# A change to a kernel

A Trainium2 kernel in Tile. Each change is traced through the code before it is run; then its result is given, and at the end why.

## The inputs

From the reference program:

~~~python
D_MODEL = 1024
BATCH = 1
SEQ = 512
DEPTH = 1
FOX_HEADS = 8
FOX_HEAD_DIM = 64
FOX_WIDTH = FOX_HEADS * FOX_HEAD_DIM
Q_BLOCK = 128
SSD_HEADS = 8
SSD_HEAD_DIM = 64
SSD_WIDTH = SSD_HEADS * SSD_HEAD_DIM
SSD_GROUPS = 2
SSD_STATE = 64
SSD_CONV = 4
SSD_CHUNK = 128
SSD_CONV_DIM = SSD_WIDTH + 2 * SSD_GROUPS * SSD_STATE
S5_GROUP = 16
S5_WIDTH = 512
S5_GROUPS = S5_WIDTH // S5_GROUP
S5_STATE = 64
D_FF = 2816
FFN_CONV = 3
N_BRANCH = 3
BRANCH_WIDTH = 512
ALPHA = (2 * DEPTH) ** 0.25
BETA = (8 * DEPTH) ** -0.25
LN_EPS = 1e-5
RMS_EPS = 1e-5
D_IN_PROJ = 3 * FOX_WIDTH + FOX_HEADS + SSD_WIDTH + SSD_CONV_DIM + SSD_HEADS + S5_WIDTH + N_BRANCH * D_MODEL
kernel_name = "fox_ssd_s5_gated_hybrid_deepnorm"
_first_inputs = setup_inputs
_narrow_inputs = setup_inputs
~~~

The reference program's inputs, by name, type and shape:

~~~text
x: float32 [1, 512, 1024]
w_in: float32 [1, 1024, 6416]
fox_f_bias: float32 [1, 8]
ssd_conv_w: float32 [1, 4, 768]
ssd_conv_b: float32 [1, 768]
ssd_dt_bias: float32 [1, 8]
ssd_a_log: float32 [1, 8]
ssd_d: float32 [1, 8]
ssd_norm_w: float32 [1, 512]
s5_a_re: float32 [1, 32, 64]
s5_a_im: float32 [1, 32, 64]
s5_b_re: float32 [1, 32, 64, 16]
s5_b_im: float32 [1, 32, 64, 16]
s5_c_re: float32 [1, 32, 16, 64]
s5_c_im: float32 [1, 32, 16, 64]
s5_log_step: float32 [1, 32]
s5_d: float32 [1, 512]
s5_w_glu: float32 [1, 512, 512]
s5_b_glu: float32 [1, 512]
w_branch: float32 [1, 3, 512, 1024]
b_gate: float32 [1, 3, 1024]
w_out: float32 [1, 1024, 1024]
ln1_g: float32 [1, 1024]
ln1_b: float32 [1, 1024]
ffn_w_up: float32 [1, 1024, 5632]
ffn_conv_w: float32 [1, 3, 5632]
ffn_conv_b: float32 [1, 5632]
ffn_w_down: float32 [1, 2816, 1024]
ln2_g: float32 [1, 1024]
ln2_b: float32 [1, 1024]
~~~

## The kernel

This version passes the check below. Parts that the changes do not touch are left out, as marked.

~~~python
from contextlib import ExitStack
import numpy as np
import concourse.bass as bass
import concourse.tile as tile
from concourse import mybir
from concourse._compat import with_exitstack
F32 = mybir.dt.float32
F32R = mybir.dt.float32r
I32 = mybir.dt.int32
AF = mybir.ActivationFunctionType
ALU = mybir.AluOpType
AX = mybir.AxisListType
P = 128
L = 512
D = 1024
KT = D // P
NB = L // P
H = 8
DFF = 2816
NF = DFF // P
ALPHA = 2.0 ** 0.25
EPS = 1e-5
BIG = 1e30
# ... lines 24 to 37 left out
for _n, _w in [("b_gate", 24), ("ssd_w", 24), ("ssd_b", 6), ("norm_w", 4), ("b_glu", 4),
               ("ln1_g", 8), ("ln1_b", 8), ("ffn_w", 132), ("ffn_b", 44),
               ("a_re", 16), ("a_im", 16), ("log_step", 16), ("a_log", 8), ("ssd_d", 8)]:
# ... lines 41 to 62 stand in the diff
        self.prefetch(self.used + 1 + self.ahead)
        self.used += 1
        return self.out[self.used - 1]
@with_exitstack
def hybrid_trunk_kernel(ctx: ExitStack, tc: tile.TileContext, a, out, taps=None):
    nc = tc.nc
    pe, dve, act, pool, sp = nc.tensor, nc.vector, nc.scalar, nc.gpsimd, nc.sync
    def tap(name, ap):
        if taps is not None and name in taps:
            sp.dma_start(out=taps[name], in_=ap)
    const = ctx.enter_context(tc.tile_pool(name="const", bufs=1))
    rawp = ctx.enter_context(tc.tile_pool(name="rawp", bufs=2))
    ringp = ctx.enter_context(tc.tile_pool(name="ringp", bufs=4))
# ... lines 76 to 81 stand in the diff
    def ps(shape=(P, 512)):
        return psp.tile(list(shape), F32, name="ps", tag="ps")
    def s2(shape, dt=F32, name="s2"):
# ... lines 85 to 90 stand in the diff
        return tiny.tile(list(shape), F32, name=name, tag=name, bufs=bufs)
    def tt(o, x, y, op, eng=None):
        (eng or dve).tensor_tensor(out=o, in0=x, in1=y, op=op)
    def ts(o, x, s1, op0, s2_=None, op1=None, eng=None):
        if op1 is None:
            (eng or dve).tensor_scalar(out=o, in0=x, scalar1=s1, scalar2=None, op0=op0)
        else:
            (eng or dve).tensor_scalar(out=o, in0=x, scalar1=s1, scalar2=s2_, op0=op0, op1=op1)
    def stt(o, x, s, y, op0, op1):
        dve.scalar_tensor_tensor(out=o, in0=x, scalar=s, in1=y, op0=op0, op1=op1)
    def split(hi, lo, x, scale=None):
        if scale is None:
            act.activation(hi, x, AF.Copy)
            tt(lo, x, hi.bitcast(F32), ALU.subtract)
        else:
            act.activation(hi, x, AF.Copy, scale=scale)
            stt(lo, x, scale, hi.bitcast(F32), ALU.mult, ALU.subtract)
    def mm3(o, w, x, first, last):
        pe.matmul(o, w[0], x[0], start=first, stop=False)
        pe.matmul(o, w[0], x[1], start=False, stop=False)
        pe.matmul(o, w[1], x[0], start=False, stop=last)
    def col(n, i, j=None):
        c0 = COLS[n][0]
        return cols[:, c0 + i:c0 + (i + 1 if j is None else j)]
    def last1(x):
        return x.rearrange("p (a o) -> p a o", o=1)
    plan = [(("u", j), a["w_u"][j]) for j in range(4)]
    plan += [(("xbc", j), a["w_xbc"][j]) for j in range(6)]
    plan += [(("z", j), a["w_z"][j]) for j in range(4)]
    plan += [(("v", j), a["w_v"][j]) for j in range(4)]
    for j in range(4):
        plan += [(("q", j), a["w_q"][j]), (("k", j), a["w_k"][j])]
    GLU_AT = 8
    gates = [(r, j) for j in range(KT) for r in range(3)]
    for n, (r, j) in enumerate(gates):
        if n == GLU_AT:
# ... lines 127 to 142 stand in the diff
    xraw = {}
    def load_x(k):
        xraw[k] = s2([P, L], name="xraw")
        sp.dma_start(out=xraw[k], in_=a["xT"][k])
    load_x(0)
    split(fd[0], fd[1], fdw)
    W.prefetch(1)
    split(xp[0][0], xp[0][1], xraw[0])
    load_x(1)
    split(xp[1][0], xp[1][1], xraw[1])
    load_x(2)
    W.prefetch(2)
# ... lines 155 to 157 left out
    ident = small([P, P], "ident")
    tri = small([P, P], "tri")
    def gemm_T(wid, consume):
        wh, wl = W.get(*wid)
        o = acc()
# ... lines 163 to 183 stand in the diff
        yield
    def fill_first():
        fps = ps([16, L])
        o = [acc() for _ in range(4)]
        for i in range(4):
            wh, wl = W.get("u", i)
            for kk in range(2):
                k = 2 * i + kk
                if k + 2 < KT:
                    split(xp[k + 2][0], xp[k + 2][1], xraw[k + 2])
                if k + 4 < KT:
                    load_x(k + 4)
                if k == 2:
                    sp.dma_start(out=fdc, in_=a["fd_cols"])
                    sp.dma_start(out=cols, in_=a["cols"])
                    sp.dma_start(out=ident, in_=a["ident"])
                mm3(fps, (fd[0][:, k, :], fd[1][:, k, :]), xp[k], k == 0, k == KT - 1)
# ... lines 201 to 207 stand in the diff
        V["fd_y"] = y
# ... lines 209 to 214 stand in the diff
    spl, cumt = small([P, 4, 16], "spl"), small([P, 4, 16], "cumt")
    drc = tc.dram_tile([16, L], F32, name="drc")
    hw = small([P, 30], "hw")
    hbg, hb_gate = small([P, 4], "hbg"), small([P, 24], "hb_gate")
    def fd_task():
        fd_y = V.pop("fd_y")
        y_ps = ps([P, 4, 16])
        for b in range(NB):
            pe.transpose(y_ps[:, b, :], fd_y[:, b * P:(b + 1) * P], ident[0:16, 0:16])
        S64 = [P, 64]
        yk = tmp(S64, "fdyk", 1)
        dve.tensor_copy(yk, y_ps.rearrange("p a b -> p (a b)"))
        e_, s_, s2_, p_ = (tmp(S64, "fd" + c_, 1) for c_ in "espq")
        stt(e_, yk, -1.0, yk, ALU.mult, ALU.max)
        act.activation(e_, e_, AF.Exp, scale=-1.0)
        wd = small([P, 16], "wd")
# ... lines 231 to 237 stand in the diff
        tt(s2_, s_, s_, ALU.mult)
        ts(p_, s2_, LOG1P[7], ALU.mult)
        for c_ in (6, 5, 4, 3, 2, 1):
            stt(p_, p_, LOG1P[c_], s2_, ALU.add, ALU.mult)
        stt(p_, p_, LOG1P[0], s_, ALU.add, ALU.mult)
# ... lines 243 to 249 stand in the diff
        ones = small([16, P], "ones")
        dve.memset(ones, 1.0)
        cum = s2([16, L], name="cum")
        init = None
        for b in range(NB):
            s = slice(b * P, (b + 1) * P)
            if b:
                init = tmp([16, 1], "cini", 4)
# ... lines 258 to 264 stand in the diff
            pe.transpose(ct_ps[:, b, :], cum[:, b * P:(b + 1) * P], ident[0:16, 0:16])
        dve.tensor_copy(cumt, ct_ps)
# ... lines 267 to 273 stand in the diff
        k, r, p, keep = (tmp(S16, "ex" + c_, 1) for c_ in "krpm")
        ki = tiny.tile(S16, I32, name="exi", tag="exi", bufs=1)
        ts(keep, x, EXP_LO, ALU.is_ge)
        ts(r, x, EXP_LO, ALU.max, EXP_HI, ALU.min)
        ts(k, r, LOG2E, ALU.mult, MAGIC, ALU.add)
        ts(k, k, MAGIC, ALU.subtract)
        stt(r, k, -LN2_HI, r, ALU.mult, ALU.add)
        stt(r, k, -LN2_LO, r, ALU.mult, ALU.add)
        ts(p, r, EXP_C[7], ALU.mult)
        for j in (6, 5, 4, 3, 2, 1):
            stt(p, p, EXP_C[j], r, ALU.add, ALU.mult)
        ts(p, p, 1.0, ALU.add)
        ts(k, k, 127.0, ALU.add, 8388608.0, ALU.mult)
        dve.tensor_copy(ki, k)
        tt(p, p, keep, ALU.mult)
# ... lines 289 to 300 left out
    def s5_const():
# ... lines 302 to 313 left out
        are, aim = col("a_re", 0, 16), col("a_im", 0, 16)
        ts(q_["lre"], are, -1e-4, ALU.min)
        exp_acc(q_["st"], col("log_step", 0, 16))
        tt(q_["x"], q_["lre"], q_["st"], ALU.mult)
        tt(q_["th"], aim, q_["st"], ALU.mult)
        ts(q_["k"], q_["th"], INV_TWO_PI, ALU.mult, MAGIC, ALU.add)
        ts(q_["k"], q_["k"], MAGIC, ALU.subtract)
        for c_ in (TWO_PI_HI, TWO_PI_MID, TWO_PI_LO):
            stt(q_["th"], q_["k"], -c_, q_["th"], ALU.mult, ALU.add)
        ts(q_["th"], q_["th"], PI_SAFE, ALU.min, -PI_SAFE, ALU.max)
        act.activation(q_["sn"], q_["th"], AF.Sin)
        act.activation(q_["hs"], q_["th"], AF.Sin, scale=0.5)
# ... lines 326 to 328 left out
        tt(q_["rho"], q_["rho"], q_["rho"], ALU.mult)
        tt(q_["cs"], q_["hs"], q_["hs"], ALU.mult)
# ... lines 331 to 337 stand in the diff
        tt(q_["den"], q_["den"], q_["x"], ALU.add)
        dve.reciprocal(q_["r2"], q_["den"])
# ... lines 340 to 345 left out
        tt(q_["x"], q_["x"], q_["y"], ALU.subtract)
# ... lines 347 to 359 left out
        t1, t2, t3, t4 = (s2([P, 16, 16]) for _ in range(4))
        tt(t1, bpr[:, 0], krb, ALU.mult)
        tt(t2, bpr[:, 1], kib, ALU.mult)
        tt(bb[:, 0], t1, t2, ALU.subtract)
        tt(t3, bpr[:, 1], krb, ALU.mult)
        tt(t4, bpr[:, 0], kib, ALU.mult)
        tt(bb[:, 1], t3, t4, ALU.add)
# ... lines 367 to 373 stand in the diff
        for _ in range(3):
            vr, vi = tmp(S16, "s5ur", 3), tmp(S16, "s5ui", 3)
# ... lines 376 to 383 left out
        while n < 64:
            for v_ in range(2):
# ... lines 386 to 394 left out
                tt(er[:, :, n:2 * n], e4[0][:, 0], e4[0][:, 1], ALU.subtract, pool)
                tt(ei[:, :, n:2 * n], e4[1][:, 0], e4[1][:, 1], ALU.add, pool)
            n *= 2
            if n < 64:
                vr, vi = tmp(S16, "s5ur", 3), tmp(S16, "s5ui", 3)
# ... lines 400 to 406 stand in the diff
        pr = slice(4 * qt, 4 * qt + 4)
        SH = [P, 4, 8, 16]
# ... lines 409 to 412 left out
        im_ = [s2(SH, name="s5I") for _ in range(2)]
# ... lines 414 to 416 left out
        tt(im_[0], t1, t2, ALU.subtract)
        t1, t2 = s2(SH), s2(SH)
# ... lines 419 to 425 stand in the diff
                r = slice(64 * hf, 64 * hf + 64)
                pj = 4 * qt + j
# ... lines 428 to 431 left out
        for hf in range(2):
            act.copy(gsb[:, :, hf, :], g_ps[hf])
        tt(gsb[96:128], gsb[96:128], dsk[96:128, qt].rearrange("p (a b c) -> p a b c", a=4, b=2), ALU.add)
        sp.dma_start(out=drg[0:128, P * qt:P * qt + P], in_=gsb.rearrange("p a b c -> p (a b c)"))
        it = []
        for v_ in range(2):
            tp = ps([P, 4, P])
            for jj in range(2):
                for ri in range(2):
                    pe.transpose(tp[:, 2 * jj + ri, :], im_[ri][:, 2 * v_ + jj].rearrange("p s h -> p (s h)"), ident)
# ... lines 442 to 448 stand in the diff
            sp.dma_start(out=mt, in_=bass.AP(drg.tensor, drg.offset + P * qt + 64 * v_,
                                             [[4 * P, P], [16 * 4 * P, 8], [1, 64]]))
            mts.append(mt)
        om = [s2(SH, name="s5O") for _ in range(2)]
# ... lines 453 to 455 left out
        tt(om[0], t1, t2, ALU.add, pool)
        t1, t2 = s2(SH), s2(SH)
# ... lines 458 to 470 stand in the diff
        dru = tc.dram_tile([P, 512], F32, name="dru%d" % qt)
        sp.dma_start(out=dru, in_=up.rearrange("p s c -> p (s c)"))
        s5u[qt] = dru
    def u_load(qt):
        uu = s2([P, 8, 64], name="s5U")
        src = s5u[qt].rearrange("(g h) (s c) -> s h g c", h=16, c=64)
        for s_ in range(8):
            sp.dma_start(out=uu[16 * s_:16 * s_ + 16], in_=src[s_])
# ... lines 479 to 485 stand in the diff
        Er, Ei = SC["E"][qt // 2]
        v = ps([P, 2, 4, 64])
        for j in range(4):
            for hf in range(2):
                r = slice(64 * hf, 64 * hf + 64)
# ... lines 491 to 501 left out
        tt(wv[:, 1], tb[:, 0], tb[:, 1], ALU.subtract)
        sc = s2([P, 2, 256], name="s5S")
        rh = SC["rho"][qt // 2][:, pr].rearrange("p a c -> p (a c)")
# ... lines 505 to 511 stand in the diff
        sr, si = sv[:, 0, :, 0:63], sv[:, 1, :, 0:63]
        er, ei = Er[:, pr, 0:63], Ei[:, pr, 0:63]
        ta, tb = s2([P, 2, 4, 63]), s2([P, 2, 4, 63])
        tt(ta[:, 0], sr, er, ALU.mult)
        tt(ta[:, 1], si, ei, ALU.mult)
        tt(xx[:, 0, :, 1:64], ta[:, 0], ta[:, 1], ALU.subtract)
# ... lines 518 to 524 stand in the diff
                g = 2 * j + hf
                r = slice(64 * hf, 64 * hf + 64)
                pe.matmul(y[hf][:, j, :], mm_[g], uu[:, g, :], start=True, stop=False)
                for ri in range(2):
                    pe.matmul(y[hf][:, j, :], om[ri][r, j].rearrange("p t h -> p (t h)"), xx[r, ri, j, :],
                              start=False, stop=(ri == 1))
# ... lines 531 to 557 stand in the diff
        for jj in range(2):
            j = 2 * i + jj
            o = acc()
            for k in range(4):
                s = slice((4 * jj + k) * P, (4 * jj + k + 1) * P)
                mm3(o, (wh[:, s], wl[:, s]), s5y[k][1], k == 0, k == 3)
            th = s2([P, L], name="gth")
            act.activation(th, o, AF.Tanh, scale=0.25, bias=hbg[:, j:j + 1])
            r = s2([P, L], name="yc")
            stt(r, th, 1.0, s5y[j][0], ALU.add, ALU.mult)
            rv = r.rearrange("p (s c) -> p c s", c=64)
            ycT.append(pair("yc"))
            hv, lv = (x_.rearrange("p (c s) -> p c s", s=8) for x_ in ycT[j])
# ... lines 571 to 576 stand in the diff
            c_ = s2([P, L], name="cv")
            act.activation(c_, o, AF.Identity, scale=hw[:, 4 * j + 3:4 * j + 4], bias=hw[:, 24 + j:25 + j])
            for d_ in (1, 2, 3):
                stt(c_[:, d_:], o[:, :L - d_], hw[:, 4 * j + 3 - d_:4 * j + 4 - d_], c_[:, d_:], ALU.mult, ALU.add)
            th = s2([P, L], name="cvt")
            act.activation(th, c_, AF.Tanh)
            r = s2([P, L], name="xbc")
            stt(r, th, 1.0, c_, ALU.add, ALU.mult)
            xbc[j] = r
        return f
    def z_consume(b, o):
        th = s2([P, L], name="zth")
        act.activation(th, o, AF.Tanh, scale=0.5)
        z_ = s2([P, L], name="z")
# ... lines 591 to 597 left out
    def ssd_chunk(c):
# ... lines 599 to 605 left out
        for g in range(2):
            r = slice(64 * g, 64 * g + 64)
            pe.matmul(cbp[g], xbc[4][r, t], xbc[5][r, t], start=True, stop=True)
# ... lines 609 to 612 left out
        for j in range(4):
            pe.transpose(xps[:, j, :], xbc[j][:, t], ident)
# ... lines 615 to 618 left out
        tt(xd, xv, b8(col("ssd_d", 0, 8)), ALU.mult)
        if c < NB - 1:
            bps = ps([P, P])
# ... lines 622 to 628 stand in the diff
            for h in range(4):
                ts(d_[:, h, :], arow[g][:, h, :], acs[:, 4 * g + h:4 * g + h + 1], ALU.subtract, 0.0, ALU.min)
            act.activation(d_, d_, AF.Exp)
            df.append(d_)
        ea = tmp([P, 8], "ea")
        act.activation(ea, acs, AF.Exp)
        if c < NB - 1:
            de = tmp([P, 8], "de")
            for g in range(2):
                tt(de[:, 4 * g:4 * g + 4], arow[g][:, :, P - 1], acs[:, 4 * g:4 * g + 4], ALU.subtract)
            act.activation(de, de, AF.Exp)
            cd = tmp([P, 4], "cd")
# ... lines 641 to 653 stand in the diff
        ysum = s2(S8, name="ysum")
        tt(ysum, yp, xd, ALU.add)
        if c:
            yo = [ps([P, 4, 64]) for _ in range(2)]
            for g in range(2):
                r = slice(64 * g, 64 * g + 64)
                pe.matmul(yo[g].rearrange("p a b -> p (a b)"), xbc[5][r, t],
                          st["s"][r].rearrange("p a b -> p (a b)"), start=True, stop=True)
            yof = s2(S8, name="yof")
            for g in range(2):
                h4 = slice(4 * g, 4 * g + 4)
                tt(yof[:, h4], yo[g], last1(ea[:, h4]).to_broadcast([P, 4, 64]), ALU.mult)
            tt(ysum, ysum, yof, ALU.add)
        if c < NB - 1:
            sps = ps([P, 4, 64])
            for g in range(2):
                r = slice(64 * g, 64 * g + 64)
# ... lines 671 to 682 left out
        ss = tmp([P, 2], "ss")
        junk = s2([P, 256], name="junk")
# ... lines 685 to 691 stand in the diff
        yn = s2(S8, name="yn")
        for g in range(2):
# ... lines 694 to 700 stand in the diff
            tp = ps([P, L])
            for b in range(NB):
                pe.transpose(tp[:, b * P:(b + 1) * P], yb_tok[b].rearrange("p a b -> p (a b)")[:, j * P:(j + 1) * P],
                             ident)
            r = s2([P, L], name="yT")
            act.activation(r, tp, AF.Copy, scale=col("norm_w", j))
# ... lines 707 to 713 stand in the diff
            qT[j] = s2([P, L], name="qT")
            act.mul(qT[j], o, -0.125)
        return f
    def k_consume(j):
        def f(o):
            kT[j] = s2([P, L], name="kT")
            act.copy(kT[j], o)
        return f
    def v_consume(b, o):
        vt[b] = s2([P, L], name="v")
# ... lines 724 to 726 left out
    fox_units = [(h, i) for h in range(H) for i in range(NB)]
    def fox_rel(u):
        h, i = fox_units[u]
# ... lines 730 to 733 left out
        pool.affine_select(out=rel[:, i * P:n], in_=rel[:, i * P:n], pattern=[[-1, P]], compare_op=ALU.is_ge,
                           fill=BIG, base=0, channel_multiplier=1)
# ... lines 736 to 748 left out
        act.activation(sc, sc, AF.Exp, scale=-1.0, bias=mn, accum_out=fx["sm", h][:, i:i + 1])
        fx["sc", u] = sc
    def fox_tr(u):
        h, i = fox_units[u]
        n = (i + 1) * P
        sc = fx.pop(("sc", u))
        tp = ps([P, n])
        for b in range(i + 1):
            pe.transpose(tp[:, b * P:(b + 1) * P], sc[:, b * P:(b + 1) * P], ident)
        pt = s2([P, n], name="pt")
        act.copy(pt, tp)
        fx["pt", u] = pt
    def fox_pv(u):
        h, i = fox_units[u]
        if i == 0:
            fx["y", h] = ps([P, 4, 64])
        yp = fx["y", h]
        pt = fx.pop(("pt", u))
        for b in range(i + 1):
            pe.matmul(yp[:, i, :], pt[:, b * P:(b + 1) * P], vt[b][:, 64 * h:64 * h + 64],
                      start=(b == 0), stop=(b == i))
        if i == NB - 1:
            rc = tmp([P, 4], "rc")
            dve.reciprocal(rc, fx.pop(("sm", h)))
            if h % 2 == 0:
                fx["ya", h // 2] = s2([P, 4, 2, 64], name="ya")
            tt(fx["ya", h // 2][:, :, h % 2, :], fx.pop(("y", h)), last1(rc).to_broadcast([P, 4, 64]), ALU.mult)
    def fox_out(j):
        ya = fx.pop(("ya", j))
        tp = ps([P, L])
        for b in range(NB):
            pe.transpose(tp[:, b * P:(b + 1) * P], ya[:, b].rearrange("p a b -> p (a b)"), ident)
        yaT.append(pair("ya"))
        r = s2([P, L], name="yaf")
        act.copy(r, tp)
        split(yaT[j][0], yaT[j][1], r)
        tap("ya%d" % j, r)
# ... lines 786 to 809 stand in the diff
        def f(o):
            g = s2([P, L], name="gate")
            act.activation(g, o, AF.Tanh, scale=0.5, bias=hb_gate[:, 8 * r + j:8 * r + j + 1])
            gt[r, j] = g
# ... lines 814 to 910 stand in the diff
            r = s2([P, L], name="cv3")
            act.activation(r, o, AF.Identity, scale=col("ffn_w", w0 + 2), bias=col("ffn_b", ch))
            for d_ in (1, 2):
                stt(r[:, d_:], o[:, :L - d_], col("ffn_w", w0 + 2 - d_), r[:, d_:], ALU.mult, ALU.add)
            return r
        def ffn_consume(j, ov, og):
            v_ = conv3(ov, j)
            g_ = conv3(og, NF + j)
            act.activation(g_, g_, AF.Silu)
            tt(v_, v_, g_, ALU.mult)
            hT[j] = pair("hT")
            split(hT[j][0], hT[j][1], v_)
        def up(o, wt, t):
            for k in range(KT):
                s = slice(k * P, (k + 1) * P)
                mm3(o[:, t], (wt[0][:, s], wt[1][:, s]), (x1T[k][0][:, t], x1T[k][1][:, t]), k == 0, k == KT - 1)
        def down(o, wt, i):
            for kk in range(2):
                k = 2 * i + kk
                s = slice(kk * 512, (kk + 1) * 512)
                for b in range(NB):
                    t = slice(b * P, (b + 1) * P)
                    hh, hl = hT[k][0][:, t], hT[k][1][:, t]
# ... lines 934 to 973 stand in the diff
        for b in range(NB):
            t = slice(b * P, (b + 1) * P)
            for i in range(NF // 2 - NR, NF // 2):
                for kk in range(2):
                    k = 2 * i + kk
                    wh, wl = res[k - NF + 2 * NR]
                    hh, hl = hT[k][0][:, t], hT[k][1][:, t]
# ... lines 981 to 1008 stand in the diff
def _tiles_t(w, c0, n):
# ... lines 1010 to 1019 left out
def layout(i):
# ... lines 1021 to 1039 left out
    dn = g["ffn_w_down"][0]
    d["w_dn"] = c(np.stack([_tiles_n(dn, 0), _tiles_n(dn, 512)]))
# ... lines 1042 to 1044 left out
    keep = np.repeat(np.array([1, 0], np.float32), 8)
# ... lines 1046 to 1089 left out
~~~

## The check

Each version is built for the chip and then run in the instruction-level simulator with its race detector on. The run must end, and the outputs must be finite and agree with the reference within bounds. A version can fail by a data race, a semaphore race, a deadlock, NaN or inf, wrong values, a read of memory that it has not written, or a refusal by the build. The simulator fills memory that was never written with NaN and refuses most reads of bytes that still belong to an earlier tile. Tile gives a tile its slot at its first write; tiles of one tag take their slots in the order in which the code first writes them, while other ready work may be reordered; a deadlock over slots is found when the kernel is built.

## Change 1, to the kernel above

~~~diff
--- before.py
+++ after.py
@@ -41,22 +41,34 @@
     COLS[_n] = (_c, _c + _w)
     _c += _w
 NCOLS = _c
-NSLOT = 76
+NSLOT = 60
+DNLAG = 2
 class Stream:
-    def __init__(self, tc, raw, ring, ahead, plan):
+    def __init__(self, tc, raw, ring, ahead, plan, slots, keep):
         self.tc, self.nc, self.raw, self.ring, self.ahead = tc, tc.nc, raw, ring, ahead
+        self.slots, self.keep = slots, keep
         self.plan, self.out, self.made, self.used = plan, [], 0, 0
     def prefetch(self, n):
         nc = self.nc
         while self.made < min(n, len(self.plan)):
-            with self.tc.high_priority():
-                w = self.raw.tile([P, 1024], F32, name="wraw", tag="wraw")
-                nc.sync.dma_start(out=w, in_=self.plan[self.made][1])
+            key, src = self.plan[self.made]
+            w = self.raw.tile([P, 1024], F32, name="wraw", tag="wraw")
+            nc.sync.dma_start(out=w, in_=src)
+            if key in self.keep:
+                r = []
+                for hf in range(2):
+                    hi, lo = (self.slots.tile([P, 512], F32R, name="wk" + c_, tag="s2") for c_ in "hl")
+                    ws = w[:, hf * 512:(hf + 1) * 512]
+                    nc.scalar.activation(hi, ws, AF.Copy)
+                    nc.vector.tensor_tensor(out=lo, in0=ws, in1=hi.bitcast(F32), op=ALU.subtract)
+                    r.append((hi, lo))
+            else:
                 hi = self.ring.tile([P, 1024], F32R, name="whi", tag="whi")
                 lo = self.ring.tile([P, 1024], F32R, name="wlo", tag="wlo")
                 nc.scalar.activation(hi, w, AF.Copy)
                 nc.vector.tensor_tensor(out=lo, in0=w, in1=hi.bitcast(F32), op=ALU.subtract)
-            self.out.append((hi, lo))
+                r = (hi, lo)
+            self.out.append(r)
             self.made += 1
     def get(self, *key):
         assert self.plan[self.used][0] == key, (self.plan[self.used][0], key)
@@ -76,6 +88,7 @@
     accp = ctx.enter_context(tc.tile_pool(name="accp", bufs=4, space=bass.MemoryType.PSUM))
     psp = ctx.enter_context(tc.tile_pool(name="psp", bufs=4, space=bass.MemoryType.PSUM))
     tiny = ctx.enter_context(tc.tile_pool(name="tiny", bufs=1))
+    xpool = ctx.enter_context(tc.tile_pool(name="xpool", bufs=4))
     half = ctx.enter_context(tc.tile_pool(name="half", bufs=NSLOT))
     def acc(shape=(P, 512)):
         return accp.tile(list(shape), F32, name="acc", tag="acc")
@@ -85,6 +98,9 @@
         return half.tile(list(shape), dt, name=name, tag="s2")
     def pair(name):
         return s2([P, L], F32R, name=name + "h"), s2([P, L], F32R, name=name + "l")
+    def x_tiles(name):
+        t = [tuple(xpool.tile([P, 4, L], F32R, name=name + c_, tag="x8") for c_ in "hl") for _ in range(2)]
+        return t, [(t[k // 4][0][:, k % 4, :], t[k // 4][1][:, k % 4, :]) for k in range(KT)]
     def small(shape, name, dt=F32):
         return const.tile(list(shape), dt, name=name, tag=name)
     def tmp(shape, name, bufs=2):
@@ -127,16 +143,17 @@
             plan += [(("glu", i), a["w_glu"][i]) for i in range(2)]
         plan += [(("gate", r, j), a["w_gate"][8 * r + j])]
     plan += [(("br", r, i), a["w_branch"][r, i]) for i in range(4) for r in range(3)]
-    plan += [(("out", p_, k), a["w_out"][k]) for p_ in range(2) for k in range(KT)]
+    plan += [(("out", k), a["w_out"][k]) for k in range(KT)]
     for j in range(NF):
         plan += [(("val", j), a["w_up"][j]), (("ffg", j), a["w_up"][NF + j])]
-        if j % 2 and j > 1:
-            plan += [(("dn", 0, j // 2 - 1), a["w_dn"][0, j // 2 - 1])]
-    plan += [(("dn", 0, NF // 2 - 1), a["w_dn"][0, NF // 2 - 1])]
+        if j % 2 and j >= 2 * DNLAG + 1:
+            plan += [(("dn", 0, j // 2 - DNLAG), a["w_dn"][0, j // 2 - DNLAG])]
+    plan += [(("dn", 0, i), a["w_dn"][0, i]) for i in range(NF // 2 - DNLAG, NF // 2)]
     NR = 4
+    keep = {("out", k) for k in range(KT)}
     plan += [(("dn", 1, i), a["w_dn"][1, i]) for i in range(NF // 2 - NR)]
-    W = Stream(tc, rawp, ringp, 2, plan)
-    xp = [pair("xt") for _ in range(KT)]
+    W = Stream(tc, rawp, ringp, 2, plan, half, keep)
+    _, xp = x_tiles("xt")
     fdw = s2([P, KT, 16], name="fdw")
     sp.dma_start(out=fdw, in_=a["w_fd"])
     fd = s2([P, KT, 16], F32R, name="fdh"), s2([P, KT, 16], F32R, name="fdl")
@@ -163,21 +180,23 @@
         for k in range(KT):
             s = slice(k * P, (k + 1) * P)
             mm3(o, (wh[:, s], wl[:, s]), xp[k], k == 0, k == KT - 1)
+            if k == 3:
+                yield
         consume(o)
+        yield
     def gemm_N(nm, consume):
         o = [acc() for _ in range(NB)]
-        for i in range(4):
-            wh, wl = W.get(nm, i)
-            for kk in range(2):
-                k = 2 * i + kk
-                s = slice(kk * 512, (kk + 1) * 512)
-                for b in range(NB):
-                    t = slice(b * P, (b + 1) * P)
-                    xh, xl = xp[k][0][:, t], xp[k][1][:, t]
-                    pe.matmul(o[b], xh, wh[:, s], start=(k == 0), stop=False)
-                    pe.matmul(o[b], xh, wl[:, s], start=False, stop=False)
-                    pe.matmul(o[b], xl, wh[:, s], start=False, stop=(k == KT - 1))
-            if i < 3:
+        for k in range(KT):
+            if k % 2 == 0:
+                wh, wl = W.get(nm, k // 2)
+            s = slice((k % 2) * 512, (k % 2 + 1) * 512)
+            for b in range(NB):
+                t = slice(b * P, (b + 1) * P)
+                xh, xl = xp[k][0][:, t], xp[k][1][:, t]
+                pe.matmul(o[b], xh, wh[:, s], start=(k == 0), stop=False)
+                pe.matmul(o[b], xh, wl[:, s], start=False, stop=False)
+                pe.matmul(o[b], xl, wh[:, s], start=False, stop=(k == KT - 1))
+            if k < KT - 1:
                 yield
         for b in range(NB):
             consume(b, o[b])
@@ -201,7 +220,8 @@
                 for j in range(4):
                     s = slice(kk * 512 + j * P, kk * 512 + (j + 1) * P)
                     mm3(o[j], (wh[:, s], wl[:, s]), xp[k], k == 0, k == KT - 1)
-            yield
+                if k < KT - 1:
+                    yield
         sp.dma_start(out=tri, in_=a["tri"])
         y = s2([16, L], name="fd_y")
         ts(y, fps, fdc[:, 0:1], ALU.add, fdc[:, 1:2], ALU.mult)
@@ -209,6 +229,7 @@
         for j in range(4):
             u_consume(j, o[j])
         ts(hw, col("ssd_w", 0, 30), 0.5, ALU.mult)
+        yield
     V = {}
     Wt = {}
     mhalf = small([P, 4], "mhalf")
@@ -231,7 +252,7 @@
         dve.memset(wd[:, 0:8], -1.0)
         act.activation(wd[:, 8:16], col("a_log", 0, 8), AF.Exp)
         ts(wd[:, 8:16], wd[:, 8:16], -1.0, ALU.mult)
-        yield
+        yield 1
         ts(s_, e_, 2.0, ALU.add)
         dve.reciprocal(s_, s_)
         tt(s_, s_, e_, ALU.mult)
@@ -243,7 +264,7 @@
         stt(spl.rearrange("p a b -> p (a b)"), yk, 0.0, p_, ALU.max, ALU.add)
         ld = small([P, 4, 16], "ld")
         tt(ld, spl, wd.rearrange("p (o a) -> p o a", o=1).to_broadcast([P, 4, 16]), ALU.mult)
-        yield
+        yield 1
         ld_ps = ps([16, L])
         for b in range(NB):
             pe.transpose(ld_ps[:, b * P:(b + 1) * P], ld[:, b, :], ident)
@@ -258,7 +279,7 @@
                 tt(init, cum[:, b * P - 1:b * P], fdc[:, 2:3], ALU.mult)
             dve.tensor_tensor_scan(out=cum[:, s], data0=ones, data1=ld_ps[:, s],
                                    initial=init if b else 0.0, op0=ALU.mult, op1=ALU.add)
-        yield
+        yield 1
         sp.dma_start(out=drc, in_=cum)
         ct_ps = ps([P, 4, 16])
         for b in range(NB):
@@ -267,7 +288,7 @@
         ts(hbg, col("b_glu", 0, 4), 0.5, ALU.mult)
         ts(hb_gate, col("b_gate", 0, 24), 0.5, ALU.mult)
         V["cum"] = True
-        yield
+        yield 1
     S16 = [P, 16]
     SC = {}
     def exp_acc(o, x):
@@ -331,7 +352,7 @@
         ts(q_["cs"], q_["cs"], -2.0, ALU.mult, 1.0, ALU.add)
         tt(q_["ar"], q_["mag"], q_["cs"], ALU.mult)
         tt(q_["ai"], q_["mag"], q_["sn"], ALU.mult)
-        yield
+        yield 2
         ts(q_["nre"], q_["ar"], 1.0, ALU.subtract)
         tt(q_["den"], q_["lre"], q_["lre"], ALU.mult)
         tt(q_["x"], aim, aim, ALU.mult)
@@ -367,7 +388,7 @@
         ncim = s2([P, 16, 16], name="s5ncim")
         ts(ncim, cpr[:, 1], -1.0, ALU.mult)
         SC.update(Tr=Tr, Ti=Ti, bb=bb, ncim=ncim, cre=cpr[:, 0], dsk=dsk)
-        yield
+        yield 2
         E_ = [(s2([P, 8, 64], name="s5Er"), s2([P, 8, 64], name="s5Ei")) for _ in range(2)]
         rho_ = [s2([P, 8, 64], name="s5rho") for _ in range(2)]
         ur, ui = q_["cs"], q_["sn"]
@@ -400,7 +421,7 @@
                 cmul(vr, vi, ur, ui, ur, ui, S16, pool, "cc")
                 ur, ui = vr, vi
         SC.update(E=E_, rho=rho_)
-        yield
+        yield 2
     s5m, s5u, s5y = {}, {}, {}
     def s5_prep(qt):
         Tr, Ti, bb, ncim, cre, dsk = (SC[n] for n in ("Tr", "Ti", "bb", "ncim", "cre", "dsk"))
@@ -419,7 +440,7 @@
         tt(t1, pw(Tr, 1), ch(bb[:, 1, pr]), ALU.mult)
         tt(t2, pw(Ti, 1), ch(bb[:, 0, pr]), ALU.mult)
         tt(im_[1], t1, t2, ALU.add)
-        yield
+        yield 3
         g_ps = [ps([P, 4, 16]) for _ in range(2)]
         for j in range(4):
             for hf in range(2):
@@ -442,7 +463,7 @@
             i_ = s2([P, 2, 2, P], name="s5IT")
             act.copy(i_.rearrange("p a b c -> p (a b) c"), tp)
             it += [i_[:, 0], i_[:, 1]]
-        yield
+        yield 2
         mm_, mts = [], []
         for v_ in range(2):
             mt = s2([P, 8, 64], name="s5Mt")
@@ -458,13 +479,13 @@
         tt(t1, pw(Tr, 0), ch(ncim[:, pr]), ALU.mult, pool)
         tt(t2, pw(Ti, 0), ch(cre[:, pr]), ALU.mult, pool)
         tt(om[1], t1, t2, ALU.subtract, pool)
-        yield
+        yield 2
         for v_ in range(2):
             m_ = s2([P, 4, 8, 16], name="s5M")
             pool.tensor_copy(m_.rearrange("p g t h -> p t g h"), mts[v_].rearrange("p t (g h) -> p t g h", h=16))
             mm_ += [m_[:, g].rearrange("p t h -> p (t h)") for g in range(4)]
         s5m[qt] = (mm_, it, om)
-        yield
+        yield 2
     def u_consume(qt, o):
         up = s2([P, 8, 64], name="up")
         act.copy(up.rearrange("p s c -> p c s"), o.rearrange("p (c s) -> p c s", s=8))
@@ -479,7 +500,7 @@
         s5u[qt] = uu
     def s5_run(qt):
         u_load(qt)
-        yield
+        yield 2
         mm_, it, om = s5m.pop(qt)
         uu = s5u.pop(qt)
         pr = slice(4 * (qt % 2), 4 * (qt % 2) + 4)
@@ -505,7 +526,7 @@
         for ri in range(2):
             dve.tensor_tensor_scan(out=sc[:, ri, :], data0=rh, data1=w[:, ri, :], initial=0.0,
                                    op0=ALU.mult, op1=ALU.add)
-        yield
+        yield 2
         xx = s2([P, 2, 4, 64], name="s5X")
         dve.memset(xx[:, :, :, 0:1], 0.0)
         sv = sc.rearrange("p r (a c) -> p r a c", c=64)
@@ -518,7 +539,7 @@
         tt(tb[:, 0], sr, ei, ALU.mult)
         tt(tb[:, 1], si, er, ALU.mult)
         tt(xx[:, 1, :, 1:64], tb[:, 0], tb[:, 1], ALU.add)
-        yield
+        yield 2
         y = [ps([P, 4, 64]) for _ in range(2)]
         for hf in range(2):
             for j in range(4):
@@ -531,27 +552,26 @@
         ysb = s2([P, 4, 2, 64], name="s5Y")
         for hf in range(2):
             act.copy(ysb[:, :, hf, :], y[hf])
-        yield
+        yield 2
         dry = tc.dram_tile([P, 512], F32, name="dry%d" % qt)
         dst = dry.rearrange("(g h) (t c) -> t h g c", h=16, c=64)
         for t in range(8):
             sp.dma_start(out=dst[7 - t], in_=ysb[16 * t:16 * t + 16].rearrange("p a b c -> p (a b) c"))
-        yield
-        yield
+        yield 4
         yt = s2([P, 512], name="s5yt")
         sp.dma_start(out=yt, in_=dry)
-        yield
+        yield 2
         g1, g2 = s2([P, 512]), s2([P, 512], name="s5g2")
         tt(g1, yt, yt, ALU.mult, pool)
         ts(g1, g1, 0.044715, ALU.mult, 1.0, ALU.add, eng=pool)
         tt(g1, g1, yt, ALU.mult, pool)
-        yield
+        yield 2
         act.activation(g1, g1, AF.Tanh, scale=GELU_C)
         gy = pair("gy")
         stt(g2, g1, 1.0, yt, ALU.add, ALU.mult)
         split(gy[0], gy[1], g2)
         s5y[qt] = (g2, gy)
-        yield
+        yield 2
     ycT = []
     def glu_unit(i):
         wh, wl = W.get("glu", i)
@@ -571,6 +591,7 @@
             split(hv, lv, rv, 0.25)
             tap("yc%d" % j, ycT[j][0].bitcast(F32))
             tap("ycl%d" % j, ycT[j][1].bitcast(F32))
+            yield
     xbc, zt = {}, {}
     def xbc_consume(j):
         def f(o):
@@ -622,7 +643,7 @@
             pe.transpose(bps, xbc[4][:, t], ident)
             bsb = s2([P, P], name="bsb")
             act.copy(bsb, bps)
-        yield
+        yield 2
         df = []
         for g in range(2):
             d_ = s2([P, 4, P], name="df")
@@ -641,13 +662,13 @@
             for g in range(2):
                 r = slice(64 * g, 64 * g + 64)
                 act.activation(cd[r], arow[g][r, :, P - 1], AF.Exp)
-        yield
+        yield 2
         for g in range(2):
             tt(df[g], df[g], cbm[:, g, :].rearrange("p (o l) -> p o l", o=1).to_broadcast([P, 4, P]), ALU.mult)
         if c < NB - 1:
             xde = s2(S8, name="xde")
             tt(xde, xdt, b8(de), ALU.mult, pool)
-        yield
+        yield 2
         yp = ps([P, 8, 64])
         for h in range(8):
             pe.matmul(yp[:, h, :], df[h // 4][:, h % 4, :], xdt[:, h, :], start=True, stop=True)
@@ -685,7 +706,7 @@
         for g in range(2):
             act.activation(junk, yz[:, 4 * g:4 * g + 4, :].rearrange("p a b -> p (a b)"), AF.Square,
                            accum_out=ss[:, g:g + 1])
-        yield
+        yield 2
         ts(ss, ss, 1.0 / 256, ALU.mult, EPS, ALU.add, eng=pool)
         rs = tmp([P, 2], "rs")
         tt(rs, ss, mhalf[:, 0:2], ALU.pow, pool)
@@ -694,7 +715,7 @@
             ts(yn[:, 4 * g:4 * g + 4, :], yz[:, 4 * g:4 * g + 4, :], rs[:, g:g + 1], ALU.mult)
         yb_tok[c] = yn
         tap("yn%d" % c, yn)
-        yield
+        yield 2
     ybT = []
     def yb_task():
         for j in range(4):
@@ -707,7 +728,7 @@
             ybT.append(pair("yb"))
             split(ybT[j][0], ybT[j][1], r)
             if j % 2:
-                yield
+                yield 2
     qT, kT, vt = {}, {}, {}
     def q_consume(j):
         def f(o):
@@ -786,24 +807,24 @@
     def fox_task():
         nu = len(fox_units)
         pend = []
-        for u in range(-6, nu + 3):
+        for u in range(-6, nu + 6):
+            if 0 <= u - 4 < nu:
+                fox_pv(u - 4)
+                h, i = fox_units[u - 4]
+                if i == NB - 1 and h % 2:
+                    pend.append((u + 1, h // 2))
             if 0 <= u - 2 < nu:
-                fox_pv(u - 2)
-                h, i = fox_units[u - 2]
-                if i == NB - 1 and h % 2:
-                    pend.append((u, h // 2))
-            if 0 <= u - 1 < nu:
-                fox_tr(u - 1)
+                fox_tr(u - 2)
             if 0 <= u < nu:
                 fox_score(u)
             if 0 <= u + 6 < nu:
                 fox_rel(u + 6)
             if pend and u > pend[0][0]:
                 fox_out(pend.pop(0)[1])
-            if u >= 0 and u % 2:
-                yield
+            if u >= 0:
+                yield 1
         while pend:
-            yield
+            yield 1
             fox_out(pend.pop(0)[1])
     gt, mT = {}, []
     def gate_consume(r, j):
@@ -814,97 +835,122 @@
         return f
     def merge(i):
         ybr = [yaT, ybT, ycT]
-        wb = [W.get("br", r, i) for r in range(3)]
-        for jj in range(2):
-            j = 2 * i + jj
-            m = None
-            for r in range(3):
+        m = [None, None]
+        for r in range(3):
+            wb = W.get("br", r, i)
+            for jj in range(2):
+                j = 2 * i + jj
                 o = acc()
                 for k in range(4):
                     s = slice((4 * jj + k) * P, (4 * jj + k + 1) * P)
-                    mm3(o, (wb[r][0][:, s], wb[r][1][:, s]), ybr[r][k], k == 0, k == 3)
+                    mm3(o, (wb[0][:, s], wb[1][:, s]), ybr[r][k], k == 0, k == 3)
                 g = gt.pop((r, j))
                 stt(g, g, 1.0, o, ALU.add, ALU.mult)
-                if m is not None:
-                    tt(g, g, m, ALU.add, pool)
-                m = g
+                if r:
+                    tt(g, g, m[jj], ALU.add, pool if r == 1 else dve)
+                m[jj] = g
+        for jj in range(2):
             mT.append(pair("mT"))
-            split(mT[j][0], mT[j][1], m, 0.5)
+            split(mT[2 * i + jj][0], mT[2 * i + jj][1], m[jj], 0.5)
     def fillers():
         yield from fill_first()
         for j in range(6):
-            gemm_T(("xbc", j), xbc_consume(j))
-            yield
+            yield from gemm_T(("xbc", j), xbc_consume(j))
         yield from gemm_N("z", z_consume)
         yield from gemm_N("v", v_consume)
         for j in range(4):
-            gemm_T(("q", j), q_consume(j))
-            yield
-            gemm_T(("k", j), k_consume(j))
-            yield
+            yield from gemm_T(("q", j), q_consume(j))
+            yield from gemm_T(("k", j), k_consume(j))
         for n, (r, j) in enumerate(gates):
             if n == GLU_AT:
                 for i in range(2):
-                    glu_unit(i)
-                    yield
-            gemm_T(("gate", r, j), gate_consume(r, j))
-            yield
+                    yield from glu_unit(i)
+            yield from gemm_T(("gate", r, j), gate_consume(r, j))
     def output_and_ffn():
+        HS = [slice(0, 512), slice(512, 1024)]
         def bcast_row(nm):
             r = [s2([P, 512], name=nm) for _ in range(2)]
             for hf in range(2):
                 sp.dma_start(out=r[hf], in_=a[nm][:, hf * 512:(hf + 1) * 512].broadcast_to([P, 512]))
             return r
         ln1g, ln1b = bcast_row("ln1_g"), bcast_row("ln1_b")
-        x1T = [pair("x1T") for _ in range(KT)]
+        x1g, x1T = x_tiles("x1T")
         drx = [tc.dram_tile([P, D], F32, name="drx%d" % b) for b in range(NB)]
-        HS = [slice(0, 512), slice(512, 1024)]
-        def norm_stats(r):
-            bs = tmp([P, 2, 6], "bs", 4)
-            for hf in range(2):
-                dve.bn_stats(out=bs[:, hf, :], in_=r[hf])
+        def bn(bs, hf, r):
+            dve.bn_stats(out=bs[:, hf, :], in_=r)
+        def norm_scalars(bs):
             mv = tmp([P, 2], "mv", 4)
             dve.bn_aggr(out=mv, in_=bs)
             rs = tmp([P, 1], "lrs", 4)
-            ts(rs, mv[:, 1:2], EPS, ALU.add)
+            ts(rs, mv[:, 1:2], EPS, ALU.add, eng=pool)
             tt(rs, rs, mhalf[:, 0:1], ALU.pow, pool)
             return mv[:, 0:1], rs
         def norm1(b, o):
             xr = [s2([P, 512], name="xr") for _ in range(2)]
+            bs = tmp([P, 2, 6], "bs", 4)
             for hf in range(2):
                 sp.dma_start(out=xr[hf], in_=a["x"][b * P:(b + 1) * P, HS[hf]])
+            yield 1
+            for hf in range(2):
                 stt(xr[hf], xr[hf], ALPHA, o[hf], ALU.mult, ALU.add)
-            mean, rs = norm_stats(xr)
+                bn(bs, hf, xr[hf])
+            mean, rs = norm_scalars(bs)
+            xh = [s2([P, 512], name="xh") for _ in range(2)]
+            for hf in range(2):
+                ts(xh[hf], xr[hf], mean, ALU.subtract, rs, ALU.mult)
+            yield 1
             t = slice(b * P, (b + 1) * P)
             for hf in range(2):
-                xh = s2([P, 512], name="xh")
-                ts(xh, xr[hf], mean, ALU.subtract, rs, ALU.mult)
                 tp = ps([P, 4, P])
                 for kk in range(4):
-                    pe.transpose(tp[:, kk, :], xh[:, kk * P:(kk + 1) * P], ident)
+                    pe.transpose(tp[:, kk, :], xh[hf][:, kk * P:(kk + 1) * P], ident)
+                f = s2([P, 4, P], name="x1f")
                 for kk in range(4):
                     k = 4 * hf + kk
-                    f = tmp([P, P], "x1f", 4)
-                    act.activation(f, tp[:, kk, :], AF.Identity, scale=col("ln1_g", k), bias=col("ln1_b", k))
-                    split(x1T[k][0][:, t], x1T[k][1][:, t], f)
+                    if kk % 2:
+                        act.activation(f[:, kk, :], tp[:, kk, :], AF.Identity, scale=col("ln1_g", k),
+                                       bias=col("ln1_b", k))
+                    else:
+                        ts(f[:, kk, :], tp[:, kk, :], col("ln1_g", k), ALU.mult, col("ln1_b", k), ALU.add)
+                split(x1g[hf][0][:, :, t], x1g[hf][1][:, :, t], f)
+            yield 1
+            for hf in range(2):
                 x1 = s2([P, 512], name="x1")
-                tt(x1, xh, ln1g[hf], ALU.mult, pool)
+                tt(x1, xh[hf], ln1g[hf], ALU.mult, pool)
                 tt(x1, x1, ln1b[hf], ALU.add, pool)
                 sp.dma_start(out=drx[b][:, HS[hf]], in_=x1)
-        for p_ in range(2):
-            o = [[acc() for _ in range(2)] for _ in range(2)]
+            yield 1
+        def out_block(b, wo):
+            o = [acc() for _ in range(2)]
+            t = slice(b * P, (b + 1) * P)
             for k in range(KT):
-                wh, wl = W.get("out", p_, k)
-                for bb_ in range(2):
-                    t = slice((2 * p_ + bb_) * P, (2 * p_ + bb_ + 1) * P)
-                    mh, ml = mT[k][0][:, t], mT[k][1][:, t]
-                    for hf in range(2):
-                        s = slice(hf * 512, (hf + 1) * 512)
-                        pe.matmul(o[bb_][hf], mh, wh[:, s], start=(k == 0), stop=False)
-                        pe.matmul(o[bb_][hf], mh, wl[:, s], start=False, stop=False)
-                        pe.matmul(o[bb_][hf], ml, wh[:, s], start=False, stop=(k == KT - 1))
-            for bb_ in range(2):
-                norm1(2 * p_ + bb_, o[bb_])
+                if b == 0:
+                    wo.append(W.get("out", k))
+                mh, ml = mT[k][0][:, t], mT[k][1][:, t]
+                for hf in range(2):
+                    wh, wl = wo[k][hf]
+                    pe.matmul(o[hf], mh, wh, start=(k == 0), stop=False)
+                    pe.matmul(o[hf], mh, wl, start=False, stop=False)
+                    pe.matmul(o[hf], ml, wh, start=False, stop=(k == KT - 1))
+                if k % 2:
+                    yield
+            return o
+        def advance(g):
+            if g is not None:
+                next(g, None)
+        wo, prev = [], None
+        for b in range(NB):
+            gen = out_block(b, wo)
+            cur = None
+            while True:
+                try:
+                    next(gen)
+                except StopIteration as e:
+                    cur = e.value
+                    break
+                advance(prev)
+            prev = norm1(b, cur)
+            advance(prev)
         hT = {}
         def conv3(o, ch):
             w0 = 3 * ch
@@ -934,40 +980,48 @@
                     pe.matmul(o[b], hh, wt[0][:, s], start=(k == 0), stop=False)
                     pe.matmul(o[b], hh, wt[1][:, s], start=False, stop=False)
                     pe.matmul(o[b], hl, wt[0][:, s], start=False, stop=(k == NF - 1))
+        first = [("val", 0), ("ffg", 0), ("val", 1), ("ffg", 1)]
+        wt, o2 = [], []
+        for n_ in first:
+            wt.append(W.get(*n_))
+            o2.append(acc())
+            up(o2[-1], wt[-1], slice(0, 3 * P))
+            advance(prev)
+        for i in range(4):
+            up(o2[i], wt[i], slice(3 * P, L))
+            if i % 2:
+                ffn_consume(i // 2, o2[i - 1], o2[i])
         dn0 = None
-        wt = [W.get(n_, j) for j in range(1) for n_ in ("val", "ffg")]
-        o2 = [acc() for _ in range(2)]
-        for hf in range(2):
-            for i in range(2):
-                up(o2[i], wt[i], slice(hf * 256, (hf + 1) * 256))
-        ffn_consume(0, o2[0], o2[1])
-        for j in range(1, NF):
+        for j in range(2, NF):
             ov = acc()
             up(ov, W.get("val", j), slice(0, L))
             og = acc()
             up(og, W.get("ffg", j), slice(0, L))
             ffn_consume(j, ov, og)
-            if j % 2 and j > 1:
+            if j % 2 and j >= 2 * DNLAG + 1:
                 if dn0 is None:
                     dn0 = [ps() for _ in range(NB)]
-                down(dn0, W.get("dn", 0, j // 2 - 1), j // 2 - 1)
-        res = []
+                i = j // 2 - DNLAG
+                down(dn0, W.get("dn", 0, i), i)
+        _, res = x_tiles("res")
         for i in range(NF // 2 - NR, NF // 2):
             w = rawp.tile([P, 1024], F32, name="wraw", tag="wraw")
             sp.dma_start(out=w, in_=a["w_dn"][1, i])
             for kk in range(2):
-                r_ = pair("res")
+                r_ = res[2 * (i - NF // 2 + NR) + kk]
                 split(r_[0], r_[1], w[:, HS[kk]])
-                res.append(r_)
         ln2g, ln2b = bcast_row("ln2_g"), bcast_row("ln2_b")
-        down(dn0, W.get("dn", 0, NF // 2 - 1), NF // 2 - 1)
+        for i in range(NF // 2 - DNLAG, NF // 2):
+            down(dn0, W.get("dn", 0, i), i)
         rr = []
         for b in range(NB):
             r = [s2([P, 512], name="r") for _ in range(2)]
             for hf in range(2):
                 sp.dma_start(out=r[hf], in_=drx[b][:, HS[hf]])
             stt(r[0], r[0], ALPHA, dn0[b], ALU.mult, ALU.add)
-            rr.append(r)
+            bs = tmp([P, 2, 6], "bs", 4)
+            bn(bs, 0, r[0])
+            rr.append((r, bs))
         dn1 = [acc() for _ in range(NB)]
         for i in range(NF // 2 - NR):
             down(dn1, W.get("dn", 1, i), i)
@@ -981,28 +1035,45 @@
                     pe.matmul(dn1[b], hh, wh, start=False, stop=False)
                     pe.matmul(dn1[b], hh, wl, start=False, stop=False)
                     pe.matmul(dn1[b], hl, wh, start=False, stop=(k == NF - 1))
-            r = rr[b]
+            r, bs = rr[b]
             stt(r[1], r[1], ALPHA, dn1[b], ALU.mult, ALU.add)
-            mean, rs = norm_stats(r)
+            bn(bs, 1, r[1])
+            mean, rs = norm_scalars(bs)
             for hf in range(2):
                 stt(r[hf], r[hf], mean, ln2g[hf], ALU.subtract, ALU.mult)
                 stt(r[hf], r[hf], rs, ln2b[hf], ALU.mult, ALU.add)
                 sp.dma_start(out=out[b * P:(b + 1) * P, HS[hf]], in_=r[hf])
     def memsets():
         pool.memset(mhalf, -0.5)
-        yield
-    tasks = [(0, memsets()), (1, s5_const()), (4, fd_task())]
-    tasks += [(4 + 3 * qt, s5_prep(qt)) for qt in range(4)]
-    tasks += [(7 + 3 * qt, s5_run(qt)) for qt in range(4)]
-    tasks += [(13 + 3 * c, ssd_chunk(c)) for c in range(NB)]
-    tasks += [(29, yb_task()), (20, fox_task())]
+        yield 1
+    tasks = [(0, memsets()), (3, s5_const()), (8, fd_task())]
+    tasks += [(8 + 6 * qt, s5_prep(qt)) for qt in range(4)]
+    tasks += [(14 + 6 * qt, s5_run(qt)) for qt in range(4)]
+    tasks += [(26 + 6 * c, ssd_chunk(c)) for c in range(NB)]
+    tasks += [(58, yb_task()), (40, fox_task())]
+    def drive(fill, tasks):
+        live = [[u, g] for u, g in tasks]
+        unit = 0
+        for _ in fill:
+            for e in list(live):
+                if e[0] <= unit:
+                    n = next(e[1], None)
+                    if n is None:
+                        live.remove(e)
+                    else:
+                        e[0] = unit + n
+            unit += 1
+        while live:
+            for e in list(live):
+                if e[0] <= unit:
+                    n = next(e[1], None)
+                    if n is None:
+                        live.remove(e)
+                    else:
+                        e[0] = unit + n
+            unit += 1
     with tc.manual_schedule():
-        live = []
-        for unit, _ in enumerate(fillers()):
-            live += [g for u, g in tasks if u == unit]
-            live = [g for g in live if next(g, "end") != "end"]
-        while live:
-            live = [g for g in live if next(g, "end") != "end"]
+        drive(fillers(), tasks)
         for i in range(4):
             merge(i)
         output_and_ffn()
~~~

### Trace

1. Hunks in order.
 - Stream: NSLOT 76 to 60, DNLAG 2. Keys in `keep` split into four [P,512] tiles of tag "s2"; `high_priority` goes.
 - New `xpool`, 4 slots of [P,4,L], tag "x8". It serves xt, x1T and res, which were s2 pairs.
 - Plan: "out" streams once; "dn" 0 lags by two.
 - `gemm_T`, `gemm_N`, `fill_first` and `glu_unit` yield in finer steps.
 - Tasks yield integers, start units change, and `drive` consumes both.
 - `fox_task`: tr at lag 2, pv at lag 4.
 - `merge`: r outermost.
 - `norm1`: a generator. `out_block` runs per token block. The first two FFN columns are split at 3*P, and `bn`/`bs` is split.

2. Space. Half loses 16 slots of 2048 B, 32768 B. Xpool adds 4 slots of 4*512*4 = 8192 B, 32768 B. Tiny loses "x1f", four of 512 B. The sum falls by 2 KiB.

3. Tag "x8". `xp`: t[0] hi and lo, then t[1]; index `t[k // 4][0][:, k % 4, :]` gives k = 0..7 distinct [P,L] slices. x1T is first written in norm1(0), after every gate GEMM has read xp. Res is first written after `up` for j = 21, the last reader of x1T. Index check: i = 7 gives res[0], i = 10, kk = 1 gives res[7]; the reader `res[k - NF + 2 * NR]` at k = 14 gives 0, at 21 gives 7. Each reuse follows the last read in code order, so no cycle.

4. `drive`. `next(e[1], None)` returns None at the end, and also at a bare `yield`. Every printed task yield carries a number. The bare ones that `drive` steps through are in fillers, whose value is ignored. No unseen line is judged.

5. Are producers ahead of consumers in the new units? Fill covers units 0..7. `cols` is loaded at k = 2, unit 2; s5_const starts at 3. `V["fd_y"]` and u_consume fall in unit 7; fd_task starts at 8. s5_const updates SC with Tr at unit 5 and E at 7; prep(0) starts at 8 and runs at 8, 11, 13, 15, setting s5m at 15. run(0) loads at 14 and pops at 16. Offsets of 6 keep this for qt = 3: set at 33, popped at 34.

6. Later units: xbc covers 8..19, z 20..27, v 28..35, q0 36..37, k0 38..39. Chunk 0 at 26 needs xbc; its zt read can come no earlier than the step at 32, after 27. Chunk 3 runs 44..52; yb_task starts at 58. Fox at 40 has q0 and k0; head 2 at unit 48 has q1 (41) and k1 (43). s5 run(3) ends by 48; glu begins at 68. fd's last step is 11. All are defined in time.

7. Fox. u = -6..37. Score u, tr at u+2, pv at u+4, so each pop follows its set. Last pv(31) at u = 35 pends (36, 3), and `u > 36` fires at 37. yaT reaches four pairs. `("y", h)` is one ps tile at a time, since pv order is unchanged; sc and pt each gain about one live tile.

8. Can s2 with 60 slots lock? Around unit 60: q/k 4, v 4, s5y 12, gates 4, yb 8, yaT 4, fox about 14, near 50. Around 71: gates 8, q/k 2, v 4, s5y 12, yb 8, yaT 6, fox 5, yc 8, scratch 2, about 55. At the end of fillers: 24 gates and 24 branch tiles. Since x tiles left the tag, 60 matches the former 76 less 16.

9. Merge with prefetch. For i = 3: branches 24, gates 6, mT 12, kept out0 and out1 8, new mT 4, sum 54. Each `wb` is consumed before the next get, two accs per r. The pool add for r = 1 has SBUF operands only.

10. Output phase. mT 16, wo 8*4 = 32, ln1g/ln1b 4: 52, leaving 8. norm1 takes xr 2, xh 2, f 2, x1 2, and releases xr after `ts`. Parts: xr loaded after block b, then four advances at k = 1, 3, 5, 7 of block b+1 run stats, transposes, x1, end. So at most one norm1 is live. Accs: block 2 needs block 0's two, released by the stt in block 1's first advance. W.get occurs only for b = 0, eight times, matching the plan; `wo[k][hf]` is an (hi, lo) pair of [P,512].

11. norm1's `tp` bank is read by ACT and DVE alternately. The Trainium skill's PSUM page says two engines on one bank and quadrant collide, reads included. Both reads are of one PSUM tile, and Tile orders same-bank accesses of two engines within a tensor. That closes it. `ts` has one PSUM tensor input and [P,1] scalars, legal on DVE. `split` into `x1g[hf][0][:, :, t]` has shape [P,4,128] on both sides. Pool's `ts` on mv is SBUF.

12. Is the ring of four locked by `first`? get("val",1) prefetches a fifth entry, val2, whose `hi` on ACT and `lo` on DVE wait for val0's last use, the second `up(o2[0], ..., slice(3 * P, L))`. That matmul needs x1T block 3. norm1(3) stats run after val0, transposes and splits after ffg0, before get("val",1). So ACT and DVE have issued them before they block. PE's val1 and ffg1 accs need block 3's accs, freed by the stt after val0. Part four uses only Pool and SP; SP's val2 load needs the raw slot of val1, already split. get("ffg",1) waits likewise on ffg0's second `up`, which precedes `ffn_consume`. PE is never held by the blocked queues.

13. The second `up` into the same acc starts with start=True at columns 384..511. The PSUM page says this clears bits of the bank, not data; columns 0..383 are finished, so values stand. First `up` reads x1T blocks 0..2, and norm1(0), norm1(1) and norm1(2) wrote them, the last during block 3.

14. FFN. Plan order after ffg1 is val2, ffg2, ...; dn at j = 5 is 0, at j = 21 is 8, then 9 and 10, matching the code; k = 21 carries stop. ps: dn0 takes four, after norm1 is finished. s2 at the end: hT 44, ln2 4, r 8 = 56 of 60. `bs` has bufs 4, held by exactly four rr entries; half 0 and half 1 are both written before `bn_aggr`.

15. Forecast: no fault was found. The riskiest access is the fifth ring entry, closed by `advance(prev)` after ffg0 writing x1T block 3 before get("val",1). What remains is slot pressure in the left-out lines of fox and ssd. A pass is expected.

Verdict before the run: it passes the check (chance of passing: 82 in 100).

### Result

The version passed the check.

## Why change 1 passed

A near version deadlocked:

~~~text
DeadlockException: Deadlock detected!
Tile ln2_g_7200 (needed by I-7202, InstDMACopy from kernel.py::874) is waiting for a slot of tag 's2' of pool 'half' (bufs=60); all of that tag's slots are held by hTh_5300, hTh_5362, hTh_5438, hTh_5514, hTh_5590, hTh_5666, hTh_5776, hTh_5852, hTh_5958, hTh_6034, hTh_6140, hTh_6216, hTh_6322, hTh_6398, hTh_6504, hTh_6580, hTh_6686, hTh_6762, hTh_6868, hTh_6944, hTh_7050, hTh_7126, hTl_5301, hTl_5363, hTl_5439, hTl_5515, hTl_5591, hTl_5667, hTl_5777, hTl_5853, hTl_5959, hTl_6035, hTl_6141, hTl_6217, hTl_6323, hTl_6399, hTl_6505, hTl_6581, hTl_6687, hTl_6763, hTl_6869, hTl_6945, hTl_7051, hTl_71 [cut]
[cut]
~~~

From that version to this one:

~~~diff
--- before.py
+++ after.py
@@ -1004,12 +1004,11 @@
                 i = j // 2 - DNLAG
                 down(dn0, W.get("dn", 0, i), i)
-        res = []
+        _, res = x_tiles("res")
         for i in range(NF // 2 - NR, NF // 2):
             w = rawp.tile([P, 1024], F32, name="wraw", tag="wraw")
             sp.dma_start(out=w, in_=a["w_dn"][1, i])
             for kk in range(2):
-                r_ = pair("res")
+                r_ = res[2 * (i - NF // 2 + NR) + kk]
                 split(r_[0], r_[1], w[:, HS[kk]])
-                res.append(r_)
         ln2g, ln2b = bcast_row("ln2_g"), bcast_row("ln2_b")
         for i in range(NF // 2 - DNLAG, NF // 2):
@@ -1048,5 +1047,5 @@
         pool.memset(mhalf, -0.5)
         yield 1
-    tasks = [(0, memsets()), (1, s5_const()), (8, fd_task())]
+    tasks = [(0, memsets()), (3, s5_const()), (8, fd_task())]
     tasks += [(8 + 6 * qt, s5_prep(qt)) for qt in range(4)]
     tasks += [(14 + 6 * qt, s5_run(qt)) for qt in range(4)]
~~~

The place most easily broken is the tail of tag "s2", now 60 slots. After `ffn_consume(21)`, `hT` holds 22 pairs, 44 tiles, each needed until the second half of the down projection has read it. The four `ln2` rows and eight `r` tiles bring the sum to 56.

The near version made `res` with `pair("res")`: eight pairs, 16 more tiles of the same tag. 44 + 16 = 60, so the first `ln2_g` tile found no slot. The message says so: `ln2_g_7200` waits on 's2' (bufs=60), and its holders begin with 22 `hTh` tiles and then the `hTl` ones. The list is cut, so the 16 `res` tiles among them are likely, by count.

No holder could leave. `hT` and `res` are last read by the `dn1` matmuls, and the `("dn", 1, i)` weight loads come later on the sync queue, behind the blocked `ln2_g` DMA.

`_, res = x_tiles("res")` puts these tiles in the four "x8" slots instead. `x1T` held them, and its last reader is `up` for j = 21, written earlier in the code, so that wait ends. The diff also moves the start of `s5_const` from unit 1 to unit 3. That line takes no part in the reported deadlock, since it changes no tile that is live at the tail; it concerns the order of step 5, where `cols` is loaded only in unit 2. The rule, slots held until the last use, here the last reader, fits the given Tile behaviour and the message.

On a chip. No chip run of this version is shown, and a pass in the simulator leaves that open.

The trace in hindsight. The forecast was right. Step 14 decided it with 44 + 4 + 8 = 56 of 60, and step 3 closed the reuse of the "x8" slots by `res`, indices 0 to 7 for k = 14 to 21. Step 15 named the fifth ring entry as the riskiest access; its closure holds, but the near run shows the tail of "s2" was the tighter place. Step 8 rested partly on estimates ("about 14", "about 55") over left-out fox and ssd lines; the passing build settles that no slot deadlock hides there.

To carry over. When a change shrinks a shared tag and moves some tiles to another pool, sum that tag's live tiles at the tail too, and check that the last readers of the holders do not need a load queued behind the waiting one.
